# A change to a kernel

A Trainium2 kernel in Tile. Each change is traced through the code before it is run; then its result is given, and at the end why.

## The inputs

From the reference program:

~~~python
D_MODEL = 1024
BATCH = 1
SEQ = 256
DEPTH = 2
N_MIXERS = 2
HEAD_DIM = 128
GDN_HEADS = D_MODEL // HEAD_DIM
GDN_CONV = 4
GDN_CHUNK = 64
NSA_Q_HEADS = D_MODEL // HEAD_DIM
NSA_KV_HEADS = NSA_Q_HEADS // 4
CMP_LEN = 32
CMP_STRIDE = 16
SLC_BLOCK = 64
SLC_TOPK = 16
WINDOW = 512
NSA_Q_BLOCK = 64
MEM_TOKENS = 256
MEM_HEADS = 4
NUM_BUCKETS = 32
MAX_DISTANCE = 128
D_FF = ((8 * D_MODEL // 3 + 255) // 256) * 256
FFN_CONV = 3
MEM_WIDTH = MEM_HEADS * HEAD_DIM
MIX_WIDTH = D_MODEL + MEM_WIDTH
GDN_COLS = 4 * GDN_HEADS * HEAD_DIM + 2 * GDN_HEADS
NSA_KV_WIDTH = NSA_KV_HEADS * HEAD_DIM
NSA_COLS = NSA_Q_HEADS * HEAD_DIM + 6 * NSA_KV_WIDTH + 3 * NSA_Q_HEADS
N_GDN = (DEPTH + 1) // 2
N_NSA = DEPTH // 2
EPS = 1e-6
GRID_W = 64
CTX_LEN = 256
HEAD_DIM_2 = 64
ATTN_WIDTH = D_MODEL // 2
N_Q_HEADS = ATTN_WIDTH // HEAD_DIM_2
N_KV_HEADS = 2
Q_GROUP = N_Q_HEADS // N_KV_HEADS
KV_WIDTH = N_KV_HEADS * HEAD_DIM_2
ATTN_SCALE = HEAD_DIM_2 ** -0.5
Q_BLOCK = 128
N_MOD = 9
def setup_inputs(seed=0):
    out = dict(first_inputs(seed))
    for name, value in second_inputs(seed + 1).items():
        if name != "x":
            out[name + "_2"] = value
    return out
def setup_inputs(seed=0):
    import zlib
    import numpy as np
    out = dict(_drawn_inputs(seed))
    spreads = {}
    factors = {'norm_mix_w': 3.047,
     'norm_ffn_w': 2.767,
     'mem_norm_w': 8.0,
     'gdn_norm_w': 4.857,
     'nsa_cmp_pos_k': 8.0,
     'nsa_cmp_pos_v': 10.825,
     'ffn_conv_b': 4.04,
     'ctx_2': 5.216,
     'b_mod_2': 3.765,
     'qk_norm_g_2': 8.0,
     'pool_scale_2': 5.241,
     'v_norm_g_2': 5.536,
     'b_sp_2': 5.444,
     'rel_bias': 2.908}
    for name, (base, spread) in spreads.items():
        noise = np.random.default_rng([zlib.crc32(name.encode()), seed]).standard_normal(out[name].shape)
        drawn = base * np.exp(spread * noise) if base else spread * noise
        out[name] = __import__('jax').numpy.asarray(drawn.astype(out[name].dtype))
    for name, factor in factors.items():
        out[name] = (out[name] * factor).astype(out[name].dtype)
    return out
~~~

## The kernel

This version passes the check below. Parts that the changes do not touch are left out, as marked.

~~~python
# ... lines 1 to 6 stand in the diff
from concourse import mybir
from concourse._compat import with_exitstack
F32 = mybir.dt.float32
F32R = mybir.dt.float32r
BF16 = mybir.dt.bfloat16
AF = mybir.ActivationFunctionType
OP = mybir.AluOpType
AX = mybir.AxisListType
P = 128
D = 1024
S = 256
KD = D // P
DFF = 2816
NFC = DFF // 256
EPS = 1e-6
NEG = -1.0e30
C_ID, C_TRIU, C_FLIP, C_MASK, C_ROPE, C_POOL = 0, 128, 256, 384, 544, 800
C_END = C_POOL + 2048
def shape_constants():
# ... lines 26 to 44 left out
    for g, w in enumerate((2, 4, 8, 16)):
# ... lines 46 to 63 left out
def interleave(gens, width):
    gens, live = list(gens), []
    while gens or live:
        while gens and len(live) < width:
            live.append(gens.pop(0))
        for g in list(live):
            if next(g, live) is live:
                live.remove(g)
def play(gens):
    for g in gens:
        next(g, None)
def pipeline(items, first, second, ahead):
    done = []
    for i in range(len(items) + ahead):
        if i < len(items):
            done.append(first(*items[i]))
        if i >= ahead:
            second(*items[i - ahead], done[i - ahead])
class Cols:
# ... lines 83 to 85 left out
    def finish(self):
        while self.rest:
            self.rest.pop(0)()
# ... lines 89 to 92 left out
class Ahead:
    def __init__(self, load):
        self.load, self.w = load, None
    def start(self):
        if self.w is None:
            self.w = self.load()
        return self.w
class Net:
    def __init__(self, ctx, tc, a, out):
        self.ctx, self.tc, self.nc, self.a, self.out = ctx, tc, tc.nc, a, out
        pool = lambda name, **k: ctx.enter_context(tc.tile_pool(name=name, **k))
        self.cst = pool("cst", bufs=1)
        self.wp = pool("wp", bufs=3)
        self.pg = pool("pg", bufs=20)
        self.scp = pool("scp", bufs=8)
        self.sm = pool("sm", bufs=4)
        self.mp = pool("mp", bufs=2)
# ... lines 110 to 116 stand in the diff
        self.n += 1
        t = self.pg.tile([P, 1024], dt, tag="pg", name=f"{name}{self.n}")
        n = int(np.prod(shape))
        return t[:, :n] if len(shape) == 1 else view(t[:, :n], shape)
    def sc(self, dt=F32):
        self.n += 1
        return self.scp.tile([P, 512], dt, tag="sc", name=f"sc{self.n}")
    def small(self, tag, n, bufs=None):
        self.n += 1
        return self.sm.tile([P, n], F32, tag=tag, name=f"{tag}{self.n}", bufs=bufs)
    def bank(self, tag="ps"):
        self.n += 1
        return self.ps.tile([P, 512], F32, tag=tag, bufs=7 if tag == "ps" else 1, name=f"{tag}{self.n}")
    def cols(self, name):
        mk = lambda s: [self.page(name + s, (4, S), F32R) for _ in range(2)]
        return Cols(mk("h"), mk("l"))
    def first_constants(self):
# ... lines 134 to 139 left out
        self.pick = self.cst.tile([P, 34], F32, name="pick")
        nc.vector.memset(self.pick, 0.0)
        nc.vector.memset(self.pick[:, 1::2], 1.0)
# ... lines 143 to 161 left out
        ps = self.bank()
        self.tr(ps[:, :r], t[:r], self.ident[:r, :r])
        nc.vector.tensor_copy(self.vec[:, c0:c0 + r], ps[:, :r])
    def constants(self):
# ... lines 166 to 171 left out
        for i, group in enumerate([
# ... lines 173 to 185 left out
    def w(self, src, shape, pages=False):
# ... lines 187 to 192 left out
        for i, x in enumerate(srcs):
            self.nc.sync.dma_start(rv[i * q:(i + 1) * q], x)
        if pages:
            hi, lo = ([self.page("w", (1024,), F32R) for _ in range(2)] for _ in range(2))
# ... lines 197 to 202 left out
            with self.held():
                self.nc.scalar.activation(hi[i], rh, AF.Copy)
            for j in range(2):
                c = slice(j * m // 2, (j + 1) * m // 2)
                self.nc.vector.tensor_tensor(lo[i][:, c], rh[:, c], hi[i][:, c].bitcast(F32), op=OP.subtract)
        hi, lo = ([y for x in xs for y in ([x[:, k * n:(k + 1) * n] for k in range(kk // 2)])] for xs in (hi, lo))
        return list(zip(hi, lo))
    def wk(self, w, k, sl=slice(None)):
        return w[k][0][:, sl], w[k][1][:, sl]
    def split(self, hi, lo, src):
        self.nc.scalar.activation(hi, src, AF.Copy)
        self.nc.vector.tensor_tensor(lo, src, hi.bitcast(F32), op=OP.subtract)
    def held(self):
        return nullcontext() if self.hold is None else self.tc.issue_after(self.hold)
    def mm(self, *a, **k):
# ... lines 218 to 232 stand in the diff
        mm(out, l[0], r[1], start=False, stop=False)
        mm(out, l[1], r[0], start=False, stop=stop)
    def rstd(self, ss, n, scale, tag):
        r = self.small(tag, n)
        self.nc.vector.tensor_scalar(r, ss, scale, EPS, op0=OP.mult, op1=OP.add)
        self.nc.gpsimd.tensor_tensor(r, r, self.mhalf[:, :n], op=OP.pow)
        return r
    def sumsq(self, x):
        ss = self.small("ss", 2)
        for c in range(2):
            self.nc.scalar.activation(self.sc(BF16), x[:, c * 512:(c + 1) * 512], AF.Square, scale=1.0 / 32,
                                      accum_out=ss[:, c:c + 1])
        return ss
    def sumsq4(self, x, out):
        junk = self.sc()
# ... lines 248 to 255 left out
    def norm_t(self, x, t, outs, ss=None, later=False):
        nc = self.nc
        r = self.row_rstd(self.sumsq(x) if ss is None else ss)
        tok = slice(t * P, (t + 1) * P)
        xn = [self.sc() for _ in range(2)]
        nc.vector.tensor_scalar(xn[0], x[:, :512], r, None, op0=OP.mult)
        nc.scalar.activation(xn[1], x[:, 512:], AF.Copy, scale=r)
        if later:
            queue = self.soon if later == "soon" else outs[0][2].rest
            queue.append(lambda: self.norm_cols(xn, tok, outs))
        else:
            self.norm_cols(xn, tok, outs)
    def norm_cols(self, xn, tok, outs):
        nc = self.nc
        for b in range(2):
            ps = view(self.transpose4([xn[b][:, k * P:(k + 1) * P] for k in range(4)]), (4, P))
            for gain, shift, o in outs:
                tmp = view(self.sc(), (4, P))
                for i in range(4):
                    k = 4 * b + i
                    g, f = gain[:, k:k + 1], 0.0 if shift is None else shift[:, k:k + 1]
# ... lines 277 to 283 left out
    def transpose4(self, ins):
        ps = self.bank()
        for i, x in enumerate(ins):
# ... lines 287 to 299 left out
    def feature_steps(self, src, c0, n, h, consume):
        for g in range(n // 256):
            w = self.wcols(src, c0 + g * 256, 256)
            ps = self.bank()
            for f in range(2):
# ... lines 305 to 307 left out
                yield
    def feature_rows(self, *args):
        for _ in self.feature_steps(*args):
# ... lines 311 to 314 left out
    def token_steps(self, src, c0, h, consume, w=None, halves=False):
        w = self.w512(src, c0) if w is None else w
        for t in range(2):
            ps = self.bank()
            for k in range(KD):
                self.mm3(ps, h.k(k, slice(t * P, (t + 1) * P)), w[k // 4][k % 4], k == 0, k == KD - 1)
                if halves and k == 3:
                    yield
            consume(t, ps)
            yield
    def token_rows(self, *args):
        for _ in self.token_steps(*args):
            pass
    def tail_rows(self, src, c0, n, h):
        nc = self.nc
        hw = (n + 512) // 2
        banks = [[self.bank() for _ in range(2)] for _ in range(2)]
# ... lines 332 to 349 left out
    def down(self, *args, **kwargs):
        for _ in self.down_steps(*args, **kwargs):
            pass
    def down_steps(self, nk, wsrc, lhs, done, streams=1, ahead=None, between={}, steps=()):
        acc = {}
        pend = []
        def half(i, w, hs, t, s, c):
            h = hs[s][t]
            for k in range(2):
                cs = slice(c * 512, (c + 1) * 512)
                self.mm3(acc[s, t][c], (h[0][:, k], h[1][:, k]), self.wk(w, k, cs),
                         i == 0 and k == 0, i == nk - 1 and k == 1)
        def run(i, w, hs, t):
            for s in range(streams):
                if i == 0:
                    acc[s, t] = [self.bank("fill" if s and t and c else "ps") for c in range(2)]
                for c in range(2):
                    half(i, w, hs, t, s, c)
                    yield
        for i in range(nk):
            w = self.w(wsrc(i), [2, D], i == nk - 1)
# ... lines 371 to 382 stand in the diff
        for s in range(streams):
            for c in range(2):
                for p in pend:
                    if self.soon and c and p is pend[-2]:
                        self.soon.pop()()
                    half(*p, 1, s, c)
                    yield
            if s == 0:
                done(0, 1, acc[0, 1])
        self.late = [lambda s=s, t=t: done(s, t, acc[s, t]) for s in range(1, streams) for t in range(2)]
    def rows2(self, i, wsrc):
# ... lines 394 to 400 stand in the diff
        hid = [[pages[(s * NFC + g) // 2][:, (s * NFC + g) % 2 * 512:][:, :512] for g in range(NFC)] for s in range(n)]
        early, turns = {}, []
        if n == 1:
            w = first.start()
            vb = [self.bank() for _ in range(2)]
            for t in range(2):
                ps = self.bank()
                for g in range(2):
                    self.xs(w[g], hs[0], t, ps[:, g * S:(g + 1) * S])
                if not t:
                    self.step()
                    hs[0].finish()
                    self.step()
                else:
                    turns.pop(0)()
# ... lines 416 to 422 left out
                turns.append(turn)
            early = {0: vb[0], 1: vb[1]}
        for g in range(NFC):
            if g in between:
                with self.tc.issue_after(self.last):
                    between[g]()
            gates, vals, w = [None] * n, [None] * n, [None] * 2
            order = [(half, s) for half in range(2) for s in reversed(range(n))]
            if g == 0:
                order.sort(key=lambda x: -x[1])
            for half, s in order:
                if half and g in early:
                    vals[0] = early[g]
                    continue
                if w[half] is None:
                    w[half] = self.wcols(w_up, half * DFF + g * 256, 256)
                ps = self.bank()
                for f in range(2):
# ... lines 441 to 448 stand in the diff
                y = gates[s] = self.sc()
                if conv is None:
                    nc.scalar.activation(y, ps, AF.Silu)
                    continue
                cw, cb = conv
                for f in range(2):
                    tap = lambda j: self.v(cw, j * 22 + 2 * g + f, 1)
                    p_, y_ = ps[:, f * S:(f + 1) * S], y[:, f * S:(f + 1) * S]
                    nc.scalar.activation(y_, p_, AF.Identity, scale=tap(2), bias=self.v(cb, 2 * g + f, 1))
                    for j in (1, 0):
                        d = 2 - j
                        nc.vector.scalar_tensor_tensor(y_[:, d:], p_[:, :S - d], tap(j), y_[:, d:],
                                                       op0=OP.mult, op1=OP.add)
                nc.scalar.activation(y, y, AF.Silu)
            for s in range(n):
                self.behind = nc.vector.tensor_tensor(hid[s][g], vals[s], gates[s], op=OP.mult).ins
        def lhs(s, i):
            hi, lo = self.sc(F32R), self.sc(F32R)
            self.split(hi, lo, hid[s][i])
            hi, lo = view(hi, (2, S)), view(lo, (2, S))
# ... lines 469 to 475 stand in the diff
            m = self.page("m")
            self.nc.sync.dma_start(m, self.a["mem"][0, t * P:(t + 1) * P])
            self.norm_t(m, t, [(self.v("mem_norm_w", layer * 8, 8), None, h)], None, True)
        return h
    def mem_kv(self, layer, h):
        nc = self.nc
        km, vm = self.page("km", (4, S)), self.page("vm", (2, 512))
        src = self.a["mem_w_kv"][layer]
        keys = self.feature_steps(src, 0, 512, h,
                                  lambda f0, ps: nc.scalar.activation(km[:, f0:f0 + 2], view(ps, (2, S)), AF.Copy))
        def steps():
            yield from keys
            yield from self.token_steps(src, 512, h, lambda t, ps: nc.scalar.activation(vm[:, t], ps, AF.Copy))
        return (km, vm), steps()
    def mem_attend(self, qm, kv):
        nc = self.nc
        km, vm = kv
        out = [self.page("mo", (2, 4, P), F32R) for _ in range(2)]
        def unit(t, hp):
# ... lines 495 to 499 left out
            yield
# ... lines 501 to 503 left out
            yield
# ... lines 505 to 511 left out
    def softmax(self, s):
        nc = self.nc
        _, a, n = s.shape
# ... lines 515 to 523 left out
    def gdn(self, h, first):
        nc, a = self.nc, self.a
        mm = self.mm
        tt, ts, stt = nc.vector.tensor_tensor, nc.vector.tensor_scalar, nc.vector.scalar_tensor_tensor
        src = a["gdn_w_in"][0]
        G = 4
# ... lines 530 to 533 left out
        def zgate(c, w=None, halves=False):
            z.append(self.page("z", (2, 512)))
            return self.token_steps(src, 3 * D + c * 512, h, lambda t, ps: nc.scalar.activation(
                z[c][:, t], ps, AF.Silu), w, halves)
        play([zgate(0, first.start())] * 2)
# ... lines 539 to 572 left out
        def conv_steps(j, nm):
            dst = [self.page(nm, (8, P)) for _ in range(2)]
            def conv(f0, ps):
# ... lines 576 to 585 left out
            return dst, self.feature_steps(src, j * D, D, h, conv)
# ... lines 587 to 589 left out
        def unit(n, hg):
            heads = range(hg * G, hg * G + G)
            hs = slice(hg * G, hg * G + G)
# ... lines 593 to 604 left out
            for i, (d_, p_) in enumerate(zip(four(dec), four(pd))):
                ts(d_, p_, gc[:, u0 + i:u0 + i + 1], 0.0, op0=OP.subtract, op1=OP.min)
            nc.scalar.activation(dec, dec, AF.Exp)
            for i, d_ in enumerate(four(dec)):
                stt(d_, d_, c[:, u0 + i:u0 + i + 1], self.triu, op0=OP.mult, op1=OP.mult)
            yield
# ... lines 611 to 617 left out
            if n == 0:
                tt(kT[n][:, hs], blk(tk), bc(kd[:, us], 2, P), op=OP.mult)
            yield
# ... lines 621 to 624 left out
            yield
            tv = self.transpose4([vT[n][:, i] for i in heads])
            tt(vT[n][:, hs], blk(tv), bc(nk[:, us], 2, P), op=OP.mult)
        def levels():
# ... lines 629 to 652 left out
            yield
            for lev in range(1, 5):
# ... lines 655 to 662 left out
                yield
# ... lines 664 to 669 left out
                yield
# ... lines 671 to 683 left out
            yield
# ... lines 685 to 694 left out
            yield
            xs = []
            for n in range(2):
# ... lines 698 to 701 left out
                xs.append(self.sc())
# ... lines 703 to 706 left out
            yield
# ... lines 708 to 721 left out
        hm.rest.pop(0)()
# ... lines 723 to 737 left out
        mix = [[self.page("mix", (8, P), F32R) for _ in range(2)] for _ in range(2)]
        hgs = [(hg, range(hg * G, hg * G + G)) for hg in range(2)]
        def chunk(n):
            ys, st = {}, None
            if n:
# ... lines 743 to 748 left out
                yield
# ... lines 750 to 755 left out
            yield
# ... lines 757 to 765 left out
            for hg, heads in hgs:
# ... lines 767 to 779 left out
                yield
        def output(n, hg):
# ... lines 782 to 791 left out
            yield
# ... lines 793 to 797 left out
        for _ in chunk(0):
# ... lines 799 to 803 left out
    def nsa_load(self):
        nc, a = self.nc, self.a
        tab, hot = self.rows = self.page("tab"), self.page("hot")
# ... lines 807 to 809 left out
    def nsa_bias(self):
        nc, a = self.nc, self.a
        self.bias = []
        tab, hot = self.rows
        ps = self.bank()
# ... lines 815 to 818 left out
        self.rows = []
        for i in range(3):
# ... lines 821 to 823 left out
            self.rows.append(r)
    def nsa_flip(self, i):
        o = self.page("bias")
        for j in range(2):
            sl = slice(j * 512, (j + 1) * 512)
            ps = self.bank()
            self.mm(ps, self.flip, self.rows[i][:, sl], start=True, stop=True)
            self.nc.scalar.activation(o[:, sl], ps, AF.Copy)
        self.bias.append(view(o, (8, P)))
    def compress(self, kc, pos, w1, w2, feature_major, o):
# ... lines 834 to 841 left out
        yield
        ps = self.bank()
        for hf in range(2):
# ... lines 845 to 847 left out
            for l in range(16):
                j = l % 4
                self.mm(ps[32 * j:32 * j + 32, :P], flat[:, hf * 16 + l], raw[:, l],
                                 start=hf == 0 and l < 4, stop=hf == 1 and l >= 12, tile_position=(0, 32 * j))
# ... lines 852 to 855 left out
        yield
        ps = self.bank()
# ... lines 858 to 860 left out
        yield
        ps = self.bank()
# ... lines 863 to 871 left out
    def nsa(self, h, first):
        nc, a = self.nc, self.a
        mm = self.mm
# ... lines 875 to 878 left out
        w = first.start()
        for t in range(2):
            if t:
                self.step()
                h.finish()
                self.step()
# ... lines 885 to 893 left out
        ck, cv = (self.compress(kcv[:, i], self.v("nsa_cmp_pos_" + x, 0, 32), a["nsa_cmp_w1_" + x][0],
                                a["nsa_cmp_w2_" + x][0], not i, o) for i, (x, o) in enumerate((("k", kc), ("v", vc))))
# ... lines 896 to 904 left out
        gates, qm = self.tail_rows(src, 2560, 24, h)
        gates = gates.rearrange("p t c -> p (t c)")
        nc.scalar.activation(gates, gates, AF.Exp, scale=-1.0)
        ts(gates, gates, 1.0, None, op0=OP.add)
        nc.vector.reciprocal(gates, gates)
        gates = view(gates, (2, 8, 3))
        bias = self.bias
        qT = [self.page("q", (4, S)) for _ in range(2)]
# ... lines 913 to 916 left out
        def unit(t, g):
            tok = slice(t * P, (t + 1) * P)
            nk = (t + 1) * P
            hs = slice(4 * g, 4 * g + 4)
            gt = gates[:, t, hs]
            if t:
                pr = [self.page("p", (4, nk)) for _ in range(2)]
# ... lines 924 to 928 left out
            for i in range(4):
# ... lines 930 to 939 left out
                if i == 1:
                    yield
# ... lines 942 to 946 left out
            tt(pc[:, :, 0:7], pcs[:, :, 0:7], bias[1 - t][:, hs, 31:P:16], op=OP.add)
            tt(pc[:, :, 7:15], pcs[:, :, 7:15], bias[2 - t][:, hs, 15:P:16], op=OP.add)
# ... lines 949 to 969 left out
            yield
            if mix[t] is None:
                mix[t] = [self.page("mix", (8, P), F32R) for _ in range(2)]
# ... lines 973 to 975 left out
            pend, first = (vc[:, g], pt[:15]), True
            po = None
            for j in range(2):
                for k in range(t + 1):
# ... lines 980 to 982 left out
                    if first:
                        po = self.bank()
                    mm(po, *pend, start=first, stop=False)
                    pend, first = (vt[:, j, k, g * P:(g + 1) * P], pt), False
                    yield
            mm(po, *pend, start=False, stop=True)
            self.split(mix[t][0][:, hs], mix[t][1][:, hs], view(po, (4, P)))
        for _ in queries(0):
# ... lines 991 to 995 left out
        return mix, mo, {i: lambda x=x: play(x) for i, x in enumerate(
            [[C, m2, m3, C], [m2, m3, C, E], [m3, E], [E, E, E, E, E]])}
    def mixed(self, layer, mix, mo, done, ahead, between={}):
        order = (4, 5, 0, 1, 2, 3)
        def lhs(s, i):
# ... lines 1001 to 1005 left out
        self.down(6, lambda i: self.rows2(order[i], self.a["w_out"][layer]), lhs, done, 1, ahead, between)
    def residual(self, rows, then, gates=None, scale=1.0):
        nc = self.nc
        def done(s, t, banks):
            ss = self.small("ss", 2)
            for c in range(2):
                cs = slice(c * 512, (c + 1) * 512)
                x = rows[s][t][:, cs]
                if gates is None:
                    nc.vector.tensor_tensor(x, x, banks[c], op=OP.add)
                else:
                    tmp = self.sc()
                    nc.vector.tensor_tensor(tmp, banks[c], gates[s][:, cs], op=OP.mult)
                    nc.vector.scalar_tensor_tensor(x, tmp, scale, x, op0=OP.mult, op1=OP.add)
                nc.scalar.activation(self.sc(BF16), x, AF.Square, scale=1.0 / 32, accum_out=ss[:, c:c + 1])
            then(s, t, ss)
        return done
    def norm_after(self, x, mods, gates=None, scale=1.0):
        out = []
        def then(s, t, ss):
            if not out:
                out.append(self.cols("h"))
            self.norm_t(x[t], t, [(*mods(), out[0])], ss, t == 1 or "soon")
        return out, self.residual([x], then, gates, scale)
    def block1(self):
        nc, a = self.nc, self.a
        self.x = [self.cst.tile([P, D], F32, name=f"x{t}") for t in range(2)]
        x = self.x
        load = lambda t: nc.sync.dma_start(x[t], a["x"][0, t * P:(t + 1) * P])
        load(0)
        self.first_constants()
        first = Ahead(lambda: self.w512(a["gdn_w_in"][0], 3 * D))
        first.start()
        load(1)
        h = self.cols("h")
        for t in range(2):
            self.norm_t(x[t], t, [(self.v("norm_mix_w", 0, 8), None, h)], None, t == 1)
# ... lines 1043 to 1049 stand in the diff
        h2, done = norm_to("norm_mix_w", 8)
        n0 = self.nsa_ahead()
        self.ffn(h, a["ffn_w_up"][0], a["ffn_w_down"][0], done, ("ffn_conv_w0", "ffn_conv_b0"), f0, n0,
                 {0: self.nsa_load, 3: self.nsa_bias, **{6 + i: lambda i=i: self.nsa_flip(i) for i in range(3)}})
        mix, mo, rest = self.nsa(h2[0], n0)
        h, done = norm_to("norm_ffn_w", 8)
        self.mixed(1, mix, mo, done, f1, rest)
        fin = self.bcast(a["final_norm_w"], self.page("fin"))
        out = []
        def final(s, t, ss):
            r = self.row_rstd(ss)
            nc.vector.scalar_tensor_tensor(x[t], x[t], r, fin, op0=OP.mult, op1=OP.mult)
            if not out:
                out.append(self.cols("h"))
            self.norm_t(x[t], t, [(*self.mods(0, 0, 0), out[0])], None, t == 1 or "soon")
        self.ffn(h, a["ffn_w_up"][1], a["ffn_w_down"][1], self.residual([x], final), ("ffn_conv_w1", "ffn_conv_b1"), f1, None,
# ... lines 1066 to 1072 stand in the diff
        cv = self.cc.rearrange("p k (r j) -> p k r j", j=2)
        for j, n in enumerate(("c_2", "c_ctx_2")):
            nc.scalar.activation(cv[:, :, :, j], bc(self.v(n, 0, 8), 2, 16), AF.Silu)
        self.modd = [self.dr.tile([2, 9 * D], F32, name=f"mod{i}") for i in range(2)]
        self.modc = [self.cst.tile([P, 2 - i, 72], F32, name=f"modc{i}") for i in range(2)]
    def mod_rows(self, layer, groups):
        nc, a = self.nc, self.a
        w = a["w_mod_2"][layer]
        blocks = [(g, 4 if g < 4 else 2, k0) for g in groups for k0 in range(0, KD, 1 if g < 4 else 2)]
        raws = []
        def load():
            g, nb, k0 = blocks[len(raws)]
            self.n += 1
            kk = 4 // nb
            raws.append(view(self.mp.tile([P, 2048], F32, tag="mraw", name=f"mraw{self.n}"), (kk, nb * 512)))
            nc.sync.dma_start(raws[-1], w[k0 * P:(k0 + kk) * P, g * 2048:g * 2048 + nb * 512].rearrange(
                "(k p) c -> p k c", p=P))
        load()
        for n, (g, nb, k0) in enumerate(blocks):
            if n + 1 < len(blocks):
                load()
            if k0 == 0:
                ps = self.bank("fill")
            kk = 4 // nb
            for k in range(kk):
                for j in range(nb):
                    self.mm(ps[32 * j:32 * j + 32], self.cc[:, k0 + k], raws[n][:, k, j * 512:(j + 1) * 512],
                            start=k0 + k == 0, stop=k0 + k == KD - 1, tile_position=(0, 32 * j))
            if k0 + kk == KD:
# ... lines 1102 to 1108 stand in the diff
        raws = []
        def load():
            j, k0 = blocks[len(raws)]
            self.n += 1
            raws.append(view(self.mp.tile([P, 2048], F32, tag="mraw", name=f"mraw{self.n}"), (2, D)))
            nc.sync.dma_start(raws[-1], w[k0 * P:(k0 + 2) * P, j * D:(j + 1) * D].rearrange("(k p) c -> p k c", p=P))
        load()
        for n, (j, k0) in enumerate(blocks):
            if n + 1 < len(blocks):
                load()
            if k0 == 0:
                self.n += 1
                sums = [self.page("sum")]
                if layer == 0 and j < 5:
                    sums.append(self.mp.tile([P, D], F32, tag="sum", bufs=1, name=f"sum{self.n}"))
            for k in range(2):
                for i, x in enumerate(sums):
                    c = self.cc[:, k0 + k, i:i + 1]
                    if k0 + k == 0:
                        nc.vector.tensor_scalar(x, raws[n][:, k], c, None, op0=OP.mult)
                    else:
                        nc.vector.scalar_tensor_tensor(x, raws[n][:, k], c, x, op0=OP.mult, op1=OP.add)
                if k or len(sums) > 1:
# ... lines 1132 to 1145 stand in the diff
        nb = len(js) * D // n
        np_, ni, c0 = 32 * nb, n // P, js[0] * D
        self.n += 1
        m = self.mp.tile([P, 512], F32, tag="mb", name=f"mb{self.n}")[:np_, :n]
        nc.sync.dma_start(m, bass.AP(tensor=bm.tensor, offset=bm.offset + c0, ap=[[n, nb], [0, 32], [1, n]]))
        nc.vector.tensor_tensor(m, ps[:np_, :n], m, op=OP.add)
        for b in range(nb):
            if (c0 + b * n) // D % 3 == 2:
                nc.sync.dma_start(self.modd[layer][:, c0 + b * n:c0 + (b + 1) * n], m[32 * b:32 * b + 2])
        yield
        ps = self.bank("fill")
        for i in range(ni):
            self.tr(ps[:, i * P:i * P + np_], m[:, i * P:(i + 1) * P], self.ident[:np_, :np_])
        for c in range(2 - layer):
            o = self.modc[layer][:, c, c0 // P:c0 // P + nb * ni].rearrange("p (b i) -> p i b", i=ni)
            nc.vector.tensor_copy(o, view(ps[:, :ni * P], (ni, 4, 32))[:, :, :nb, c])
            for j in js:
                if j % 3 == 1:
                    s = self.modc[layer][:, c, 8 * j:8 * j + 8]
                    nc.vector.scalar_tensor_tensor(s, s, 1.0, self.v("norm_g_2", layer * 24 + (j // 3) * 8, 8),
                                                   op0=OP.add, op1=OP.mult)
        yield
    def mods(self, layer, j, c=0):
        o = self.modc[layer][:, c]
        return o[:, (3 * j + 1) * 8:(3 * j + 2) * 8], o[:, 3 * j * 8:(3 * j + 1) * 8]
    def gate(self, layer, j, c=0):
        return self.bcast(self.modd[layer][c, j * D:(j + 1) * D], self.page("gate"))
# ... lines 1173 to 1175 left out
    def mixer_a(self, hs, first, out):
        h = hs[0]
        nc, a = self.nc, self.a
        mm = self.mm
# ... lines 1180 to 1211 left out
        def rotate(x, n, t, j, out):
            o, y = (view(self.sc()[:, :n * 64], (n, 64)) for _ in range(2))
# ... lines 1214 to 1228 left out
        def keys_in(s, t):
            ps = self.bank()
            self.xs(wkv, hs[1 - s], t, ps[:, :S])
# ... lines 1232 to 1244 left out
        def rows(w, t):
# ... lines 1246 to 1249 left out
        wq = first.start()
        wkv = self.wcols(src, 512, 256)
        wp = self.w512(src, 768)
        pool_in = lambda t: nc.scalar.activation(pl[:, t], rows(wp, t), AF.Copy)
        qb, kb = rows(wq, 0), keys_in(1, 0)
        h.finish()
        self.late[0]()
        q2 = [queries(0, qb)]
        ks = [keys(1, 0, kb)]
        pool_in(0)
        self.late[1]()
        qb = rows(wq, 1)
        avg = [self.page("avg", (4, S)) for _ in range(2)]
        for k in range(2):
            nc.sync.dma_start(avg[k], view(a["cst"][:, C_POOL + k * 1024:C_POOL + (k + 1) * 1024], (4, S)))
        hs[1].rest.pop(0)()
# ... lines 1266 to 1272 stand in the diff
            ps = self.bank()
            for k in range(2):
                mm(ps[:, :S], pl[:, k, g * P:(g + 1) * P], avg[k][:, g], start=k == 0, stop=k == 1)
            m = self.sc()
            hold.append(nc.scalar.activation(m[:, :S], ps[:, :S], AF.Copy).ins)
            return m
        def pool_out(g, m):
            ps = self.bank()
            mm(ps[:, :S], pw[:, g * P:(g + 1) * P], m[:, :S], start=True, stop=True)
            sc = self.v("pool_scale_2", g, 1)
            for t in range(2):
                hi, lo, p_ = mix[t][0][:, 4 + g], mix[t][1][:, 4 + g], ps[:, t * P:(t + 1) * P]
# ... lines 1285 to 1291 stand in the diff
        pool_out(0, ms[0])
        kb1 = keys_in(0, 1)
        ms.append(pooled(3))
        pool_out(1, ms[1])
        pool_out(2, ms[2])
        pool_out(3, ms[3])
        self.hold = hold[-1]
        d = out(mix)
        ks.append(keys(1, 1, kb))
# ... lines 1301 to 1311 stand in the diff
            for j in range(2):
                mm(ps[j], qT[64 * j:64 * j + 64, i, t * P:(t + 1) * P], kT[64 * j:64 * j + 64], start=True, stop=True)
            ps = [self.softmax(view(x, (1, 512)))[:, 0] for x in ps]
            yield
            pts = []
            for p in ps:
                tp = self.transpose4([p[:, k * P:(k + 1) * P] for k in range(4)])
                pts.append(self.sc())
                nc.scalar.activation(pts[-1], tp, AF.Copy)
            yield
            po = self.bank()
            for k in range(4):
                for j in range(2):
                    mm(po[64 * j:64 * j + 64, :P], vt[:, k, 64 * j:64 * j + 64], pts[j][:, k * P:(k + 1) * P],
                       start=k == 0, stop=k == 3)
            self.split(mix[t][0][:, i], mix[t][1][:, i], po[:, :P])
        A, B, C, E, F, G, H, I = (attend(t, i) for t in range(2) for i in range(4))
        play([A, d, B, d, A, C, d, B, A, E, d, C, B, F, E, C, G, E])
        play([F, d, G, d, F, H, d, G, F, I, d, H, G, I, H, I])
        for _ in d:
            pass
    def mixer_c(self, h, first):
        nc, a = self.nc, self.a
        mm = self.mm
        src = a["w_in_c_2"][0]
        mix = [[self.page("mix", (8, P), F32R) for _ in range(2)] for _ in range(2)]
        v = [self.page("v") for _ in range(2)]
        for c in range(2):
            rows = self.token_steps(src, D + c * 512, h, lambda t, ps: nc.scalar.activation(
                v[t][:, c * 512:(c + 1) * 512], ps, AF.Gelu_apprx_tanh), None if c else first.start())
            next(rows)
            if not c:
                self.step()
# ... lines 1345 to 1350 stand in the diff
            nc.vector.tensor_scalar(v[t], v[t], r, None, op0=OP.mult)
        def mul(f0, ps):
            u = self.sc()
            nc.scalar.activation(u, ps, AF.Gelu_apprx_tanh)
            ps = self.bank()
            for f in range(2):
                for t in range(2):
                    mm(ps[:, t * S + f * P:t * S + (f + 1) * P], v[t][:, (f0 + f) * P:(f0 + f + 1) * P],
                       wsT[:, f0 + f], start=True, stop=True)
            m = self.sc()
            for f in range(2):
                pv = lambda x: view(x, (2, 2, P))[:, :, f]
                nc.vector.scalar_tensor_tensor(pv(m), pv(ps), self.v("v_norm_g_2", f0 + f, 1),
                                               bc(bsp[:, (f0 + f) * P:(f0 + f + 1) * P], 1, 2),
                                               op0=OP.mult, op1=OP.add)
# ... lines 1366 to 1371 left out
    def mixer_c_load(self):
# ... lines 1373 to 1375 left out
    def mixer_c_consts(self):
# ... lines 1377 to 1381 left out
    def ctx_load(self):
        self.step(99)
# ... lines 1384 to 1386 left out
            self.nc.sync.dma_start(self.ctxt[t], self.a["ctx_2"][0, t * P:(t + 1) * P])
    def ctx_rows(self, t):
        if t == 0:
            self.hc = self.cols("hc")
        self.norm_t(self.ctxt[t], t, [(*self.mods(0, 0, 1), self.hc)], None, True)
    def block2(self):
        nc, a = self.nc, self.a
        x = self.x
        rows, gates = [x], []
        outs = []
        def then0(s, t, ss):
            if len(outs) == s:
                outs.append(self.cols("h"))
            self.norm_t(rows[s][t], t, [(*self.mods(0, 1, s), outs[s])], ss, s == 1 or t == 1 or "soon")
        def norm_to(gate, scale, mods):
# ... lines 1402 to 1413 stand in the diff
            i = (i + 2) % 4
            if i < 2:
                return [wo[(4 * j + 2 * i) * 64:(4 * j + 2 * i + 2) * 64].rearrange("(k p) c -> p k c", p=64)
                        for j in range(2)]
            return self.rows2(i, wo)
        up, dn = a["ffn_w13_2"], a["ffn_w2_2"]
        f01, f10, f11 = (self.ffn_ahead(w) for w in (up[0, 1], up[1, 0], up[1, 1]))
        mc = Ahead(lambda: self.w512(a["w_in_c_2"][0], D, True))
# ... lines 1422 to 1430 stand in the diff
        def store(s, t, ss):
            for c in range(2):
                cs = slice(c * 512, (c + 1) * 512)
                nc.sync.dma_start(self.out[0, t * P:(t + 1) * P, cs], x[t][:, cs])
        last = []
        def middle():
            self.step(99)
            last.append(self.gate(1, 8))
        self.ffn(h, up[1, 1], dn[1, 1], self.residual([x], store, last, 0.5), None, f11, middle=middle)
_INS = ['x', 'mem', 'rel_bias', 'norm_mix_w', 'norm_ffn_w', 'final_norm_w', 'mem_norm_w', 'mem_w_kv', 'w_out',
        'gdn_w_in', 'gdn_conv_w', 'gdn_a_log', 'gdn_dt_bias', 'gdn_norm_w', 'nsa_w_in', 'nsa_cmp_pos_k',
        'nsa_cmp_w1_k', 'nsa_cmp_w2_k', 'nsa_cmp_pos_v', 'nsa_cmp_w1_v', 'nsa_cmp_w2_v', 'ffn_w_up', 'ffn_conv_w',
        'ffn_conv_b', 'ffn_w_down', 'c_2', 'ctx_2', 'c_ctx_2', 'w_mod_2', 'b_mod_2', 'norm_g_2', 'ffn_w13_2',
        'ffn_w2_2', 'w_in_a_2', 'qk_norm_g_2', 'pool_w_2', 'pool_scale_2', 'w_out_a_2', 'w_in_c_2', 'v_norm_g_2',
        'w_sp_2', 'b_sp_2', 'w_out_c_2']
# ... lines 1446 to 1454 left out
def build(arrays):
    import concourse.bacc as _bacc
# ... lines 1457 to 1464 left out
def kernel(**inputs):
    from concourse.bass_utils import run_bass_kernel_spmd as _run
# ... lines 1467 to 1470 left out
~~~

## The check

Each version is built for the chip and then run in the instruction-level simulator with its race detector on. The run must end, and the outputs must be finite and agree with the reference within bounds. A version can fail by a data race, a semaphore race, a deadlock, NaN or inf, wrong values, a read of memory that it has not written, or a refusal by the build. The simulator fills memory that was never written with NaN and refuses most reads of bytes that still belong to an earlier tile. Tile gives a tile its slot at its first write; tiles of one tag take their slots in the order in which the code first writes them, while other ready work may be reordered; a deadlock over slots is found when the kernel is built. The race detector takes semaphore waits and drains, with what follows from them, as order. Queue order serves between TensorE's matmuls and transposes, except in the row-tile case below; on another engine it does not order a compute instruction's write after an earlier compute instruction's read, whatever the distance. It also counts as data races, when nothing orders them, two engines on one PSUM bank and 32-partition quadrant, reads included; two matmuls from different row tiles of one tiling mode into one bank and quadrant; and two Pool instructions in which different Q7 cores both read or both write the same 16 partitions, the cores being counted from each operand's start partition. A wait on an engine's compute instruction covers its earlier compute instructions. Most reads of SBUF or PSUM bytes last written under another tensor's name are refused, padding included.

## Change 1, to the kernel above

~~~diff
--- before.py
+++ after.py
@@ -1,6 +1,5 @@
 import math
 from contextlib import ExitStack, nullcontext
-from itertools import chain
 import numpy as np
 import concourse.bass as bass
 import concourse.tile as tile
@@ -110,7 +109,7 @@
         self.ps = pool("ps", bufs=8, space=bass.MemoryType.PSUM)
         self.dr = pool("dr", bufs=1, space=bass.MemoryType.DRAM)
         self.n = 0
-        self.fill = self.behind = None
+        self.fill, self.sums, self.behind = [], [], None
         self.soon = []
         self.hold = None
     def page(self, name, shape=(1024,), dt=F32):
@@ -218,15 +217,14 @@
         self.last = self.nc.tensor.matmul(*a, **k).ins
     def tr(self, *a, **k):
         self.last = self.nc.tensor.transpose(*a, **k).ins
-    def step(self, n=1):
-        if self.fill is not None:
-            with self.tc.issue_after(self.last), self.tc.issue_after(self.behind or self.last):
-                for _ in range(n):
-                    next(self.fill, None)
-    def steps(self):
-        while True:
-            self.step()
-            yield
+    def step(self, n=1, queue=None):
+        queue = self.fill if queue is None else queue
+        with self.tc.issue_after(self.last), self.tc.issue_after(self.behind or self.last):
+            while n and queue:
+                if next(queue[0], queue) is queue:
+                    queue.pop(0)
+                else:
+                    n -= 1
     def mm3(self, out, l, r, start, stop):
         mm = self.mm
         mm(out, l[0], r[0], start=start, stop=False)
@@ -371,12 +369,14 @@
             hs = [lhs(s, i) for s in range(streams)]
             yield from run(i, w, hs, 0)
             if i in steps:
-                self.step()
+                self.step(1, self.sums if streams > 1 else None)
             pend.append((i, w, hs))
             if i in between:
                 between[i]()
             if 0 < i < nk - 2:
                 yield from run(*pend.pop(0), 1)
+                if i in steps and streams > 1:
+                    self.step(1, self.sums)
             if ahead is not None and i == nk - 3:
                 ahead.start()
         done(0, 0, acc[0, 0])
@@ -394,7 +394,8 @@
         return wsrc[i * 256:(i + 1) * 256].rearrange("(k p) c -> p k c", p=P)
     def ffn_ahead(self, w_up):
         return Ahead(lambda: [self.wcols(w_up, DFF + g * 256, 256, True) for g in range(2)])
-    def ffn(self, hs, w_up, w_down, done, conv=None, first=None, ahead=None, between={}, middle=None, steps=()):
+    def ffn(self, hs, w_up, w_down, done, conv=None, first=None, ahead=None, between={}, middle=None, steps=(),
+            down_between={}, down_steps=()):
         nc = self.nc
         n = len(hs)
         pages = [self.page("hid") for _ in range((n * NFC + 1) // 2)]
@@ -441,8 +442,8 @@
                     self.ws(w[half], hs[s], f, ps[:, f * S:(f + 1) * S])
                     if turns:
                         turns.pop(0)()
-                    if g in steps:
-                        self.step()
+                    if g in steps and (n > 1 or f):
+                        self.step(1, self.sums)
                 if half:
                     vals[s] = ps
                     continue
@@ -469,7 +470,7 @@
             return [(hi[:, :, t * P:(t + 1) * P], lo[:, :, t * P:(t + 1) * P]) for t in range(2)]
         if middle is not None:
             middle()
-        self.down(NFC, lambda i: self.rows2(i, w_down), lhs, done, n, ahead)
+        self.down(NFC, lambda i: self.rows2(i, w_down), lhs, done, n, ahead, down_between, down_steps)
     def mem_norm(self, layer):
         h = self.cols("mem")
         for t in range(2):
@@ -1043,7 +1044,7 @@
         def norm_to(name, o):
             return self.norm_after(x, lambda: (self.v(name, o, 8), None))
         mix, mo, rest = self.gdn(h, first)
-        self.fill = self.mod_rows(0, range(1))
+        self.fill.append(self.mod_rows(0, range(1)))
         f0, f1 = (self.ffn_ahead(a["ffn_w_up"][i]) for i in range(2))
         h, done = norm_to("norm_ffn_w", 0)
         self.mixed(0, mix, mo, done, f0, rest)
@@ -1066,7 +1067,7 @@
                  {0: self.ctx_load, 2: lambda: self.ctx_rows(0), 4: lambda: self.hc.finish(), 5: lambda: self.ctx_rows(1),
                   7: lambda: self.hc.finish()})
         self.h = out[0]
-        self.fill = chain(self.mod_sums(0, range(2, 9)), self.mod_sums(1, range(2)))
+        self.sums += [self.mod_sums(0, range(2, 9)), self.mod_sums(1, range(2))]
     def mod_init(self):
         nc = self.nc
         self.cc = self.cst.tile([P, KD, 32], F32, name="cc")
@@ -1102,7 +1103,7 @@
                 yield from self.mod_out(layer, ps, range(2 * g, 2 * g + nb // 2), 512)
             else:
                 yield
-    def mod_sums(self, layer, js):
+    def mod_sums(self, layer, js, later=False):
         nc = self.nc
         w = self.a["w_mod_2"][layer]
         blocks = [(j, k0) for j in js for k0 in range(0, KD, 2)]
@@ -1132,14 +1133,18 @@
                     yield
             if k0 + 2 < KD:
                 continue
-            yield
-            ps = self.bank("fill")
-            for i, x in enumerate(sums):
-                for b in range(4):
-                    self.mm(ps[32 * b:32 * b + 32, :256], self.pick[:, 1 - i:33 - i],
-                            x[:, b * 256:(b + 1) * 256], start=i == 0, stop=i == len(sums) - 1,
-                            tile_position=(0, 32 * b))
-            yield from self.mod_out(layer, ps, (j,), 256)
+            if later:
+                self.fill.append(self.mod_sum_out(layer, j, sums))
+                continue
+            yield
+            yield from self.mod_sum_out(layer, j, sums)
+    def mod_sum_out(self, layer, j, sums):
+        ps = self.bank("fill")
+        for i, x in enumerate(sums):
+            for b in range(4):
+                self.mm(ps[32 * b:32 * b + 32, :256], self.pick[:, 1 - i:33 - i], x[:, b * 256:(b + 1) * 256],
+                        start=i == 0, stop=i == len(sums) - 1, tile_position=(0, 32 * b))
+        yield from self.mod_out(layer, ps, (j,), 256)
     def mod_out(self, layer, ps, js, n):
         nc = self.nc
         bm = self.a["b_mod_2"][layer]
@@ -1266,7 +1271,6 @@
         q2.append(queries(1, qb))
         kb = keys_in(1, 1)
         pool_in(1)
-        self.fill = chain(self.mod_rows(1, (3,)), self.mod_sums(1, range(2, 6)), self.mod_rows(1, (4,)))
         mix = [[self.page("mix", (8, P), F32R) for _ in range(2)] for _ in range(2)]
         hold = []
         def pooled(g):
@@ -1285,7 +1289,6 @@
                 nc.scalar.activation(hi, p_, AF.Copy, scale=sc)
                 nc.vector.scalar_tensor_tensor(lo, p_, sc, hi.bitcast(F32), op0=OP.mult, op1=OP.subtract)
         kb0 = keys_in(0, 0)
-        self.step()
         ms = [pooled(0), pooled(1)]
         hs[1].finish()
         ms.append(pooled(2))
@@ -1301,11 +1304,9 @@
         kc = [keys(0, 0, kb0)]
         put_queries(0, q2[0])
         kc.append(keys(0, 1, kb1))
-        self.step()
         play([d, d])
         put_keys(1, ks)
         put_queries(1, q2[1])
-        self.step()
         put_keys(0, kc)
         def attend(t, i):
             ps = [self.bank() for _ in range(2)]
@@ -1345,6 +1346,7 @@
                 h.finish()
                 self.step()
             play([rows])
+            self.step(c)
         wsT, bsp = self.wsT, self.bsp
         for t in range(2):
             r = self.row_rstd(self.sumsq(v[t]))
@@ -1402,12 +1404,15 @@
             return self.norm_after(x, lambda: self.mods(*mods), [self.gate(*gate)], scale)
         ma = Ahead(lambda: self.w512(a["w_in_a_2"][0], 0, True))
         def middle():
-            self.step(99)
+            self.step(99, self.sums)
+            self.sums.append(self.mod_sums(1, range(2, 6), True))
+        def late():
+            self.step(99, self.sums)
             self.ctx_load()
             rows.append(self.ctxt)
             gates.extend(self.gates2())
         self.ffn([self.h, self.hc], a["ffn_w13_2"][0, 0], a["ffn_w2_2"][0, 0],
-                 self.residual(rows, then0, gates, 0.5), None, None, ma, {}, middle, range(1, NFC))
+                 self.residual(rows, then0, gates, 0.5), None, None, ma, {}, middle, range(1, NFC), {8: late}, range(8))
         wo = a["w_out_a_2"][0]
         lhs = lambda mix, i: [(m[0][:, 2 * i:2 * i + 2], m[1][:, 2 * i:2 * i + 2]) for m in mix]
         def wsrc(i):
@@ -1422,9 +1427,10 @@
         h, done = norm_to((0, 5), 1.0, (0, 2))
         self.mixer_a(outs, ma, lambda mix: self.down_steps(4, wsrc, lambda s, i: lhs(mix, (i + 2) % 4), done, 1, f01, steps=range(4)))
         h2, done = norm_to((0, 8), 0.5, (1, 0))
-        self.ffn(h, up[0, 1], dn[0, 1], done, None, f01, f10, steps=range(2, 7))
+        self.ffn(h, up[0, 1], dn[0, 1], done, None, f01, f10)
         h, done = norm_to((1, 2), 0.5, (1, 1))
-        self.ffn(h2, up[1, 0], dn[1, 0], done, None, f10, mc, steps=range(1, 3), between={2: self.mixer_c_load, 5: self.mixer_c_consts})
+        self.sums.append(self.mod_sums(1, range(6, 9), True))
+        self.ffn(h2, up[1, 0], dn[1, 0], done, None, f10, mc, steps=range(1, NFC), between={2: self.mixer_c_load, 5: self.mixer_c_consts})
         mix = self.mixer_c(h[0], mc)
         h, done = norm_to((1, 5), 1.0, (1, 2))
         self.down(4, lambda i: self.rows2(i, a["w_out_c_2"][0]), lambda s, i: lhs(mix, i), done, 1, f11)
~~~

### Trace

1. The hunks in order.
- The `chain` import goes. `self.fill` becomes a list, and `self.sums` is a second list.
- `step(n, queue)` pops an exhausted generator and goes on until n yields are spent. `steps()` is removed.
- `down_steps` steps `self.sums` when `streams > 1`, once after `run(..., 0)` and once after `run(..., 1)`.
- `ffn` gains `down_between` and `down_steps`. Its loop over g steps `self.sums` only, and for n = 1 only at f = 1.
- `mod_sums(..., later=True)` appends `mod_sum_out` to `self.fill`. This touches "sum" pages (tag `pg`, 20 slots), the bank of tag `fill` (one slot), `mb`, `modc` and `modd`.
- `mixer_a` loses its fill chain and three steps. `mixer_c` gains `self.step(c)`.
- `block2` schedules `mod_sums(1, 2..5)` in the first down part and `mod_sums(1, 6..8)` in the third FFN.

2. Does the removed chain lose a modulation row? Old layer 1: sums 0..1, `mod_rows(1,(3,))` for columns 6144..8191 (j = 6, 7), sums 2..5, and `mod_rows(1,(4,))` for j = 8. New layer 1: sums 0..1, 2..5 and 6..8. All nine j are covered. Layer 0 still has `mod_rows(0, range(1))` for j = 0, 1 and sums 2..8. Coverage is complete; what remains open is the time of each write.

3. Can `step` loop for ever or skip work? With n = 1 and a generator at its end, `next` returns the sentinel, the head is popped, n stays 1 and the next head runs. With an empty queue the loop stops. A generator in `self.sums` appends to `self.fill`, a different list, so the popped head is the right one. `queue=self.sums` is an empty list at times, but the test is `is None`, so it does not fall back to `fill`. In `down_steps` with one stream the argument is None and `fill` is used as intended.

4. First FFN of block2, n = 2. Each g from 1 to 10 gives 2 halves x 2 streams x 2 f = 8 steps, 80 in all. By the printed yields the first sums need at most about 75: j 2..4 take 8 + 3 each, the other six j take 4 + 3 each. `middle` then drains with `step(99, self.sums)`. So `modd[0]` and `modc[0]` are written before `late` calls `gates2`. The `fill` bank is not held by an accumulator at this time, since the down part has not begun.

5. Then `mod_sums(1, range(2, 6), True)` gives 16 yields, one per block of two k. The down steps for i = 0..7 give 8 + 7 = 15, and `late` at i = 8 finishes the rest. Four sum pages wait in `self.fill`. `late` calls `ctx_load`, whose first line is `self.step(99)` on `fill`. All four `mod_sum_out` are therefore traced at i = 8.

6. Does this meet the accumulator on the same tag? `acc[s, t] = [self.bank("fill" if s and t and c else "ps")...]` takes the single `fill` slot for acc[1,1][1] when `run` for t = 1 first executes, at i = 1. Its last reader is `done(1, 1)`, through `self.late[1]()` in `mixer_a`. The bank of `mod_sum_out(2)` must wait for that reader, although its code stands earlier.

7. Is step 6 a cycle? `done(1, 1)` needs the acc banks, `ctxt`, a layer 0 gate and scratch. None is written by `mod_sum_out(1, ...)`, which writes `modd[1]` and `modc[1]`. The `issue_after` edges put the blocked transposes behind older matmuls, and the remaining down matmuls carry no edge to them. Other ready work may pass them. What is left is pressure: four of the 20 `pg` slots stay held until `done(1, 1)`. Among the other live pages are outs[0] and the ahead weights; the exact count of `w512` pages is in left-out lines. The norm of stream 1 is queued (`later` True), so outs[1] pages are not needed before `done(1, 1)` reads the banks. No cycle is shown by the printed lines; a slot deadlock stays possible.

8. Layer 1 rows 2..5 and their readers. `norm_to((1, 2), 0.5, (1, 1))` builds `self.gate(1, 2)`, reading `modd[1]` row 2, and later reads `modc[1]` j = 3, 4. All were traced in `late`, long before. `gate(1, 5)` is likewise covered. This closes.

9. Rows 6..8. `self.sums.append(self.mod_sums(1, range(6, 9), True))` stands before the third FFN, n = 1. g = 1 has only half 0, since vals are early, so it gives one step. g = 2..10 give two each, so 19 in all. The sums need 12 yields and one call for the end. All three `mod_sum_out` are in `fill` around g = 7. The two `self.step()` calls at the head of this FFN ran while `fill` was empty, and its down part has `down_steps=()`.

10. Who runs them before the reader? The printed lines of `mixer_c` give `self.step()` before `h.finish()`, `self.step()` after it, then `self.step(c)` with c = 0 (nothing) and c = 1 (one). That is three units.
- Unit 1: `mod_sum_out(6)`, matmuls and the bias add, to the first yield of `mod_out`.
- Unit 2: transposes and the copy into `modc[1]` columns 48..55, to the second yield.
- Unit 3: `next` ends generator 6 and pops it; n stays 1; `mod_sum_out(7)` runs to its first yield, which is before its copy into `modc`.

11. When is j = 7 read? `norm_to((1, 5), 1.0, (1, 2))` uses `self.mods(1, 2)`: gain columns `(3*2+1)*8 = 56..63`, shift columns 48..55. The following `self.down(4, ...)` has no `steps`. `done(0, 0, ...)` queues token tile 0 as "soon", and `self.soon.pop()()` runs `norm_cols` inside the same down. It reads `gain[:, k:k+1]` from columns 56..63. The copy for j = 7 needs a fourth unit. The next printed steps are in the last FFN, after this down.

12. Could another writer fill columns 56..63? `self.modc` is a `cst` tile with no memset in the printed lines. Before the change `mod_rows(1, (3,))` wrote j = 6, 7 early in the chain; that writer is gone. The end of `mixer_c` and `mixer_c_consts` are left out, and a step could stand there; the printed lines show none. On the printed lines the gain is read as never-written SBUF.

13. Remaining places. `mb` has two slots, and its tiles take them in the order in which the code first writes them. The scalar column `self.cc[...]` starts at partition 0, as do the pages. The matmuls in `mod_sum_out` are the old ones moved, with separate column tiles at 32b. Row 8 is drained by `self.step(99)` before `self.gate(1, 8)`.

14. Weighing. The wait of step 6 is heavy on slots but closes by reordering on what is printed. The count of step 10 falls one unit short: three units where the gain of j = 7 needs four, and the reader is traced first, on every schedule. The forecast is a read of memory never written, with real doubt because the tail of `mixer_c` is unseen.

Verdict before the run: it reads memory that it has not written, or goes out of bounds (chance of passing: 45 in 100).

### Result

The version read memory that it had not written, or went out of bounds.

~~~text
RuntimeError: Attempt to read data for sbuf tensor modc1_296 (id: 49) accessed memory that's uninitialized
~~~

## Trying a fix

Steps 10 to 12 found this fault: the message's modc1 is `self.modc[1]`, whose columns 56..63 (j = 7) await a fourth unit, while `mixer_c` spends three. `self.step(c)` must spend two at c = 1. The 296 and id 49 are only labels.

~~~diff
--- before.py
+++ after.py
@@ -1347,5 +1347,5 @@
                 self.step()
             play([rows])
-            self.step(c)
+            self.step(2 * c)
         wsT, bsp = self.wsT, self.bsp
         for t in range(2):
~~~

Unit 4 carries `mod_sum_out(7)` through its copy and gain update, ahead of the norm that reads columns 56..63; j = 8 still drains in `middle`. No tile is added: the same two `fill` banks of j = 7 are only taken earlier, and their readers stand in the same unit. Rows 0 to 5 are drained well before use. The remaining doubt is a race or value error in the last down or FFN, hidden so far. Chance of passing: 85 in 100.

The patched version passed the check.

The run confirms the cure, in the simulator only; the patched version was not run on a chip. Unit 4 moves into `mixer_c` and the two units of j = 8 each move up by one step, with no part of the change lost. Two details of the forecast are wrong: `ps = self.bank("fill")` of `mod_sum_out(7)` already stood in unit 3, so of its two banks only the transposes' one moves, and j = 8 is written by the two steps at the last FFN's head, `middle` merely ending its generator.

## Why change 1 failed

A generator's write exists in the program only once enough yields have been spent on it, and a reader traced earlier gets no dependency on it. Before the change `mod_rows(1, (3,))` wrote these columns early in the chain. The refusal of unwritten bytes is the check's. A chip would be harmed too: by the code, the norm would be scaled by whatever lay there. Not run.

The trace in hindsight. The forecast was right, and by the real cause. Step 10 decided it, counting three units, with step 11 placing the reader in a down part without steps. The recounts hold: 80 steps against 75 yields, 15 against 16, and 19 against 12 yields plus the end. Steps 7, 10 and 12 leaned partly on left-out lines, and step 12 said so. The message and the repair together settle the doubt of step 12: no unseen line wrote the columns first. The slot doubt of steps 6 and 7 is settled for the build, since the failing version reached the simulator. The patched version keeps that arrangement and passes the check. Step 13's order for row 8 holds, but `self.step(99)` is not what writes the row that `gate(1, 8)` reads: in both versions a step at the last FFN's head already writes it to `modd[1]`, the second step in the failing version and the first in the patched one.

To carry over. When generator work is moved to a queue that explicit steps drain, count the yields spent between the append and the first reader, and compare them with the yield that follows the needed write, counting earlier queue entries too.
